# A change to a kernel

A Trainium2 kernel in raw Bass. Each change is traced through the code before it is run; then its result is given, and at the end why.

## The inputs

From the reference program:

~~~python
D_MODEL = 1024
BATCH = 1
SEQ = 512
DEPTH = 2
N_MIXERS = 2
N_HGRN_LAYERS = (DEPTH + 1) // 2
N_DSA_LAYERS = DEPTH // 2
HGRN_EXPAND = 128
HGRN_HEADS = D_MODEL // HGRN_EXPAND
HGRN_DK = HGRN_EXPAND
HGRN_DV = D_MODEL // HGRN_HEADS
HGRN_CHUNK = 32
ATT_HEADS = 16
ATT_HEAD_DIM = D_MODEL // ATT_HEADS
ATT_KV_HEADS = 2
ATT_GROUP = ATT_HEADS // ATT_KV_HEADS
IDX_HEADS = 8
IDX_HEAD_DIM = 64
TOPK_MAX = 256
Q_BLOCK = 128
DSA_SPLITS = (ATT_HEADS * ATT_HEAD_DIM, ATT_KV_HEADS * ATT_HEAD_DIM, ATT_KV_HEADS * ATT_HEAD_DIM,
              IDX_HEADS * IDX_HEAD_DIM, IDX_HEAD_DIM, IDX_HEADS)
DSA_IN_WIDTH = sum(DSA_SPLITS)
REL_BUCKETS = 32
REL_MAX_DIST = 128
D_FF = 2816
CONV_WIDTH = 3
EPS = 1e-6
NEG_BIG = -1e30
TINY = 1e-30
N_MIXERS_2 = 3
GRID_W = 64
N_HEADS = 16
HEAD_DIM = D_MODEL // N_HEADS
N_KV_HEADS = 4
ROPE_THETA = 10000.0
HY_ORDER = 2
HY_EMB_DIM = 33
HY_FILTER_WIDTH = 64
HY_FAST_DECAY = 0.3
HY_SLOW_DECAY = 1.5
HY_TARGET = 1e-2
S5_GROUP = 16
def setup_inputs(seed=0):
    out = dict(first_inputs(seed))
    for name, value in second_inputs(seed + 1).items():
        if name != "x":
            out[name + "_2"] = value
    return out
def setup_inputs(seed=0):
    import zlib
    import numpy as np
    out = dict(_drawn_inputs(seed))
    spreads = {}
    factors = {'rel_bias': 4.501,
     'ffn_conv_b': 3.834,
     'norm1_g_2': 4.652,
     'norm2_g_2': 6.547,
     'final_g_2': 2.957,
     'attn_q_gain_2': 8.0,
     'attn_k_gain_2': 8.0,
     'hy_conv_b_2': 4.749,
     'hy_f_b1_2': 4.105,
     'hy_f_b2_2': 3.017,
     'hy_f_freq_2': 8.0,
     'ffn_conv_b_2': 8.0}
    for name, (base, spread) in spreads.items():
        noise = np.random.default_rng([zlib.crc32(name.encode()), seed]).standard_normal(out[name].shape)
        drawn = base * np.exp(spread * noise) if base else spread * noise
        out[name] = __import__('jax').numpy.asarray(drawn.astype(out[name].dtype))
    for name, factor in factors.items():
        out[name] = (out[name] * factor).astype(out[name].dtype)
    return out
~~~

## The kernel

This version passes the check below. Parts that the changes do not touch are left out, as marked.

~~~python
import math
from contextlib import ExitStack
import numpy as np
import concourse.bass as bass
from concourse import mybir
F = mybir.dt.float32
R = mybir.dt.float32r
ALU = mybir.AluOpType
ACTF = mybir.ActivationFunctionType
AX_X = mybir.AxisListType.X
MUL, ADD, SUB = ALU.mult, ALU.add, ALU.subtract
L = 512
D = 1024
NT = D // 128
DFF = 2816
CW = 2048
NRAW, NW = 3, 3
# ... lines 18 to 27 left out
STAT, OB, HB = 7, 3, 7
# ... lines 29 to 50 left out
def _vec_layout():
    at = 0
    for name, n in (
        ("attn_norm", 16), ("ffn_norm", 16), ("final_norm", 8), ("gate_norm", 1), ("lower", 8),
# ... lines 55 to 62 left out
def shape_constants():
# ... lines 64 to 100 left out
    deltas = np.abs(np.linspace(math.log(1e-2) / 1.5, math.log(1e-2) / 0.3, D, dtype=f32))
    decay = np.exp(-tl[:, None] * deltas[None, :]).astype(f32)
    c["decay"] = decay[order].reshape(4, 128, D).transpose(1, 0, 2)
# ... lines 104 to 113 left out
    def then_inc(self, sem, by):
        return self
# ... lines 116 to 120 left out
    def wait_ge(self, sem, value):
        if self.e is not None and self.seen.get(sem, 0) < value:
            self.seen[sem] = value
            self.e.wait_ge(sem, value)
# ... lines 125 to 131 left out
    def activation(self):
        return self.e.activation if self.e else nothing
# ... lines 134 to 140 left out
    def tensor_tensor(self):
        return self.e.tensor_tensor if self.e else nothing
# ... lines 143 to 172 left out
class Signals:
# ... lines 174 to 176 left out
    def mark(self, name, *events, by=1):
        self.total[name] = self.total.get(name, 0) + by
        for event in events:
            self.value[event] = (name, self.total[name])
        self.newest[name.split("_")[0]] = (name, self.total[name])
        return (self.handles[name] if self.handles else None), by
    def end(self, engine, stage):
        self.value["end", stage, engine] = self.newest[engine]
    def at(self, *event):
        if self.counted is None:
            return None, 0
        name, value = self.counted[event]
        return self.handles[name], value
def stream_plan(A):
# ... lines 191 to 195 left out
        placed, at = [], 0
# ... lines 197 to 216 left out
    for j in range(4):
        w(("hgrn", "i", j), cols(hw, 2048 + 256 * j, 256))
    for j in range(4):
        w(("hgrn", "g", j), cols(hw, 3072 + 256 * j, 256))
    for h in range(8):
        w(("hgrn", "fq", h), cols(hw, 1024 + 128 * h, 128), cols(hw, 128 * h, 128))
    dense("hgrn", "out", A["hgrn_w_out"][0])
# ... lines 224 to 252 left out
    for it in items:
        late = it["i"] >= first_after
        it["r"], it["w"] = it["i"] % NRAW, (it["i"] + late) % NW
# ... lines 256 to 260 left out
def build(nc, A, out):
    ctx = ExitStack()
    with ctx:
# ... lines 264 to 267 left out
        ps = [ctx.enter_context(nc.psum_tensor(f"ps{b}", [128, 512], F)) for b in range(8)]
        x = sb([128, NT, L])
        hh, hl = sb([128, NT, L], R), sb([128, NT, L], R)
        raw = [sb([128, CW]) for _ in range(NRAW)]
        wh = [sb([128, CW], R) for _ in range(NW)]
        wl = [sb([128, CW], R) for _ in range(NW)]
        vec = sb([128, NVEC])
        ident, ones = sb([128, 128]), sb([128, 128])
        sq = [sb([128, L]) for _ in range(2)]
# ... lines 277 to 279 left out
        eps, warm = sb([128, 1]), sb([128, 1])
# ... lines 281 to 283 left out
        cact = sb([128, 8])
# ... lines 285 to 287 left out
        with ExitStack() as st:
            xt = sb([128, 4, D], stack=st)
            oh, relb, bv = sb([32, 640], stack=st), sb([32, 16], stack=st), sb([16, 640], stack=st)
        with ExitStack() as st:
            H = Memory()
            H.I = sb([128, 4, D], stack=st)
# ... lines 294 to 342 left out
        with ExitStack() as st:
            ot = sb([128, 4, D], stack=st)
        items = {it["key"]: it for it in stream_plan(A)}
        by_number = sorted(items.values(), key=lambda it: it["i"])
        def v(name, i=0, n=1):
            a, m = VEC[name]
            assert i + n <= m
            return vec[:, a + i:a + i + n]
# ... lines 351 to 354 left out
        hold = (fw["i"] + 2) % NW
# ... lines 356 to 368 left out
        Y.ef, Y.tv = [sq[0], sq[1]], [ht[0], ht[1]]
# ... lines 370 to 390 left out
        mark, at = signals.mark, signals.at
        def pe_program(pe):
            mark, at, end = signals.mark, signals.at, signals.end
            freed = [None] * 8
            def wait_bank(b):
                for event in freed[b] or ():
# ... lines 397 to 410 left out
            def project(sem, key, banks, done, then, tile=None, ready=None, rows=None):
# ... lines 412 to 419 left out
                for k in rows:
                    for event in ready(k):
                        pe.wait_ge(*at(*event))
                    for j, bk in enumerate(banks):
# ... lines 424 to 426 left out
                        if last:
                            m.then_inc(*mark(sem, done[j], *([("used", key)] if j == 1 else [])))
                            freed[bk] = then[j]
            def project_tokens(key, c0, n, o, tt, ready):
# ... lines 431 to 433 left out
                for k in range(NT):
                    for event in ready(k):
                        pe.wait_ge(*at(*event))
                    m = product(o, [((hh[:, k, c], hl[:, k, c]), (a[:, k, c0:c0 + n], b[:, k, c0:c0 + n]))], k == 0, k == NT - 1)
# ... lines 438 to 451 left out
            def normalise(stage, i):
                freed[STAT] = [("rms", stage)]
                spread(STAT, i, ("wide", stage), ("spread", stage))
                freed[STAT] = [("t", stage, 7)]
            def residual(sem, r, keys, banks, ready, tile=None, stats=True, gain=False):
# ... lines 457 to 460 left out
                if stats:
                    kinds = (0, 1) if gain else (0,)
                    for i in kinds:
                        if i == 0:
                            wait_bank(STAT)
                        pe.wait_ge(*at("sum", r, i, 5))
                        token_sums(STAT, rb[i], ones[:, 0:1], i == 0, False, to=4 * i)
                        pe.wait_ge(*at("sq", r, i, 6))
                        token_sums(STAT, (ht if i else sq)[0], ones[:, 0:1], False, False, to=4 * i).then_inc(
                            *mark("pe_stat", ("sq_used", r, i, 6)))
                    for i in kinds:
                        pe.wait_ge(*at("sq", r, i, 7))
                        token_sums(STAT, (ht if i else sq)[1], ones[:, 0:1], False, True, to=4 * i).then_inc(
                            *mark("pe_stat", ("sq_used", r, i, 7), *([("stat", r)] if i == kinds[-1] else [])))
            def begin():
                pe.wait_ge(*at("onehot"))
                pe.wait_ge(*at("rel_bias"))
                for i in range(2):
                    pe.matmul(ps[5 + i][0:16, 0:320], relb[:, :], oh[:, 320 * i:320 * i + 320], start=True, stop=True).then_inc(
                        *mark("pe_begin", ("bias_mm", i)))
                    freed[5 + i] = [("bias", i)]
                pe.wait_ge(*at("ones"))
                pe.wait_ge(*at("ident"))
                for j in range(NT + 2):
                    if j >= 2:
                        pe.wait_ge(*at("sq0", j - 2))
                        token_sums(STAT, sq[j % 2], ones[:, 0:1], j == 2, j == NT + 1).then_inc(
                            *mark("pe_begin", ("sq0_used", j - 2), *([("stat", 0)] if j == NT + 1 else [])))
                    if j >= NT:
                        continue
                    b = j % 4
                    wait_bank(b)
                    for t in range(4):
                        pe.wait_ge(*at("xt", t))
                        m = pe.transpose(ps[b][:, 128 * t:128 * t + 128], xt[:, t, 128 * j:128 * j + 128], ident[:, :])
                    m.then_inc(*mark("pe_begin", ("x_turned", j)))
                    freed[b] = [("x", 0, j)]
            def hgrn():
                kw = dict(skip_group_check=True)
                ready = lambda k: [("h", "hgrn", k, "hi"), ("h", "hgrn", k, "lo")]
                for c in range(4):
                    key = ("hgrn", "i", c)
                    a, b = w_views(items[key])
                    wait_weights(key)
                    for tt in range(4):
                        wait_bank(tt)
                    for k in range(NT):
                        for event in ready(k):
                            pe.wait_ge(*at(*event))
                        for tt in range(4):
                            t = slice(128 * tt, 128 * tt + 128)
                            m = product(ps[tt][:, 0:256], [((hh[:, k, t], hl[:, k, t]), (a[:, k, :], b[:, k, :]))], k == 0, k == NT - 1)
                            if k == NT - 1:
                                m.then_inc(*mark("pe_hgrn", ("i_mm", c, tt), *([("used", key)] if tt == 3 else [])))
                                freed[tt] = [("i", c, tt)]
                for c in range(4):
                    project("pe_hgrn", ("hgrn", "g", c), (0, 1) if c % 2 else (2, 3), [("g_mm", 2 * c + i) for i in range(2)],
                            [[("g", 2 * c + i)] for i in range(2)], ready=ready)
                def head(h, rows):
                    project("pe_hgrn", ("hgrn", "fq", h), (0, 1), [("f_mm", h), ("q_mm", h)], [[("k_raw", h)], [("q", h)]], ready=ready, rows=rows)
                def scores(h, n, bk):
                    wait_bank(bk)
                    i = h % 2
                    if n is None:
                        pe.wait_ge(*at("q", h))
                        pe.wait_ge(*at("k", h))
                        a_, b_ = H.K[i], H.Q[i]
                    else:
# ... lines 529 to 542 left out
                    freed[bk] = [("collect", h, n)]
                def values(h):
# ... lines 545 to 562 left out
                    freed[OB] = [("o", h)]
                def head_sums(h):
                    wait_bank(HB)
                    pe.wait_ge(*at("o2", h))
                    token_sums(HB, sq[h % 2], ones[:, 0:1], True, True).then_inc(*mark("pe_hgrn", ("o2_sum", h)))
                    freed[HB] = [("rms", "head", h)]
                def head_spread(h):
                    spread(HB, (h + 1) % 2, ("wide", "head", h), ("spread", "head", h))
                    freed[HB] = [("m", h)]
                head(0, None)
                n_level = 0
                for h in range(8):
                    for i, n in enumerate(ORDER):
                        if h < 7 and i < NT:
# ... lines 577 to 586 left out
                residual("pe_hgrn", 1, [("hgrn", "out", j) for j in range(4)], ((2, 3), (4, 5)),
                         lambda k: [("h", "mix", k, "hi"), ("h", "mix", k, "lo")])
                end("pe", "hgrn")
            def ffn(n):
# ... lines 591 to 609 left out
                def down(gi):
# ... lines 611 to 613 left out
                    residual(sem, r0 + gi, [(stage, "down", gi, j) for j in range(4)], ((0, 1), (4, 5)),
                             lambda k: [("a", n, t0 + k, "hi"), ("a", n, t0 + k, "lo")],
                             tile=lambda k: (N.ah[:, (t0 + k) % ACT_RING, :], N.al[:, (t0 + k) % ACT_RING, :]),
                             stats=last, gain=n == 1)
# ... lines 618 to 629 left out
                if n in ADA:
                    ada_finish(ADA[n][2])
                    freed[6] = [("mod", n)]
                end("pe", stage)
            def attend(units, logits, value, o_of, M, s_ready, o_done):
# ... lines 635 to 637 left out
                for i in range(n + lag + 1):
                    u = i - lag
                    if 0 <= u < n:
# ... lines 641 to 647 left out
                        freed[b] = [("pt", s_ready, u)]
                    if i < n:
# ... lines 650 to 652 left out
                        freed[b] = [("logits_read", s_ready, i)]
# ... lines 654 to 675 left out
            def dsa():
# ... lines 677 to 685 left out
                for k in range(NT):
                    for o, c in ((ps[4][:, :], slice(0, 128)), (ps[5][0:8, :], slice(128, 136))):
                        m = product(o, [((a[:, k, c], b[:, k, c]), (hh[:, k, :], hl[:, k, :]))], k == 0, k == NT - 1)
                        if k == NT - 1:
                            m.then_inc(*mark("pe_dsa", *([("ki_mm",)] if c.start == 0 else [("wi_mm",), ("used", key)])))
                freed[4] = [("ki",)]
# ... lines 692 to 696 left out
                freed[5] = [("wi",)]
# ... lines 698 to 701 left out
                for tt in range(1, 4):
                    keys = 128 * (tt + 1)
                    for h in range(8):
# ... lines 705 to 709 left out
                        freed[b] = [("relu", n)]
# ... lines 711 to 716 left out
                freed[2] = [("dv",)]
# ... lines 718 to 729 left out
                freed[5], freed[6] = ([("h", "dsa_o", j, "hi"), ("h", "dsa_o", j, "lo")] for j in (6, 7))
# ... lines 731 to 733 left out
            def end_and_modulated():
                freed[STAT] = [("r2",)]
                spread(STAT, 1, ("wide", "attn", 1), ("spread", "attn"))
                spread(6, 0, ("wide", "attn", 0), ("spread", "final"))
                freed[STAT] = [("t", "attn", 7)]
                freed[6] = [("x", 9, 7)]
            def attention():
                ready = lambda k: [("h", "attn", k, "hi"), ("h", "attn", k, "lo")]
                waiting = dict(middle=[], end=[])
                def rotate_middle(n):
# ... lines 744 to 748 left out
                    token_sums(b1, sq[n % 2], T.pairs[:, :], True, True).then_inc(*mark("pe_attn", ("rot_sum", n)))
                    freed[b1] = [("rms", "rot", n)]
# ... lines 751 to 753 left out
                    freed[b2] = [("rot_sin", n)]
                def rotate_end(n):
                    b1 = ((4, 5), (6, 7))[n % 2][0]
                    spread(b1, n % 2, ("wide", "rot", n), ("spread", "rot", n))
                    freed[b1] = [("rot", n)]
# ... lines 759 to 768 left out
                for tt in range(4):
# ... lines 770 to 773 left out
                    freed[b] = [("av", tt)]
# ... lines 775 to 790 left out
                freed[5], freed[6] = ([("h", "attn_o", j, "hi"), ("h", "attn_o", j, "lo")] for j in (6, 7))
# ... lines 792 to 794 left out
            def hyena():
                ready = lambda k: [("h", "hy", k, "hi"), ("h", "hy", k, "lo")]
                for c in range(12):
                    project("pe_hy", ("hy", "in", c), ((0, 1), (2, 3))[c % 2], [("u_mm", 2 * c + i) for i in range(2)],
                            [[("u", 2 * c + i)] for i in range(2)], ready=ready)
                    if c in (3, 6):
# ... lines 801 to 810 left out
                        freed[4] = [("a_read", c // 6)]
                fwh, fwl = w_views(fw)
                ivh, ivl = w_views(iv)
                def filters(i):
                    for lt in range(4):
# ... lines 816 to 821 left out
                        freed[b] = [("filter", i, lt)]
                def filter_norm(i):
# ... lines 824 to 829 left out
                    freed[7] = [("norm", i)]
                def transform(name, i, ft, srcs):
                    wait_weights(("hy", "fw"))
                    for half, b in enumerate(((4, 5), (0, 1))[ft]):
# ... lines 834 to 840 left out
                        freed[b] = [(name, i, ft, "even" if half == 0 else "all")]
# ... lines 842 to 845 left out
                def tokens(i):
                    cq = i % 4
                    for half in range(2):
# ... lines 849 to 857 left out
                        freed[b] = [("z", i, half, "lo")]
                def invert(i):
                    wait_weights(("hy", "iv"))
                    for ft in range(2):
                        pe.wait_ge(*at("y", i, ft, "hi"))
                        pe.wait_ge(*at("y", i, ft, "lo"))
                        for ct in range(2):
# ... lines 865 to 873 left out
                            if ft == 1:
                                m.then_inc(*mark("pe_hy", ("out_mm", i, ct), *([("used", ("hy", "iv"))] if i == 7 and ct == 1 else [])))
                                freed[b] = [("conv_read", i, ct)]
# ... lines 877 to 908 left out
            def finish():
                freed[STAT] = [("rms", "final2")]
                spread(STAT, 1, ("wide", "final2"), ("spread", "final2"))
                for tt in range(4):
                    for half in range(2):
# ... lines 914 to 920 left out
                        freed[b] = [("out", tt, half)]
            begin()
            end("pe", "begin")
            normalise("hgrn", 0)
            hgrn()
            normalise("ffn0", 1)
            ffn(0)
            normalise("dsa", 0)
            dsa()
            normalise("ffn1", 1)
# ... lines 931 to 933 left out
            normalise("ffn2", 0)
            ffn(2)
            normalise("hy", 1)
            hyena()
            normalise("ffn3", 0)
            ffn(3)
            finish()
        def act_program(act):
# ... lines 942 to 945 left out
            def split(number):
                if number >= len(by_number):
                    return
                it = by_number[number]
                n, w = it["kt"] * it["n"], it["w"]
                act.wait_ge(*at("raw", it["key"]))
                if it["special"]:
                    act.wait_ge(*at("w_free", it["key"]))
                elif it["before"] is not None:
                    act.wait_ge(*at("used", by_number[it["before"]]["key"]))
                act.activation(wh[w][:, 0:n], raw[it["r"]][:, 0:n], ACTF.Copy).then_inc(*mark("act_hi", ("hi", it["key"])))
            def ahead(key):
                split(items[key]["i"] + NW)
            def rms(i, heads, bank, n, done, name):
                w = 4 * heads
                act.wait_ge(*at(*done))
                act.activation(rc[i][:, 0:w], ps[bank][:, 0:w], ACTF.Sqrt, bias=eps[:, 0:1], scale=1.0 / n).then_inc(*mark("act_stat", name))
            def shifted(stage, shift):
                for j in range(NT):
                    t = ht[j % 2]
                    if shift is None:
                        act.wait_ge(*at("t", stage, j))
                        m = act.activation(hh[:, j, :], t[:, :], ACTF.Copy)
                    else:
                        act.wait_ge(*at("t", stage, j))
                        m = act.activation(hh[:, j, :], t[:, :], ACTF.Identity, bias=mod[:, shift + j:shift + j + 1])
                    m.then_inc(*mark("act_h", ("h", stage, j, "hi")))
            def normalise(stage, i, r, shift=None):
                rms(i, 1, STAT, D, ("stat", r), ("rms", stage))
                shifted(stage, shift)
            def squares(r, j, gain):
                if j == 4:
                    act.activation(warm[:, :], eps[:, :], ACTF.Sqrt).then_inc(*mark("act_stat"))
                for i in ((0, 1) if gain else (0,)):
                    g = v("final_norm", j) if i else 1.0
                    act.wait_ge(*at("x", r, j))
                    if j == 0:
                        dst = rb[i]
                    else:
                        dst = (ht if i else sq)[j % 2]
                        if j >= 3:
                            act.wait_ge(*at("sum", r, i, j - 2))
                    act.activation(dst[:, :], x[:, j, :], ACTF.Square, scale=g).then_inc(*mark("act_sq", ("sq", r, i, j)))
            def residual(r, keys, stats=True, gain=False):
                for n in range(4):
                    if stats:
                        squares(r, 2 * n, gain)
                        squares(r, 2 * n + 1, gain)
                    ahead(keys[n])
            def begin():
# ... lines 996 to 1005 stand in the diff
                act.activation(lbt[:, 1, :], lbt[:, 0, :], ACTF.Exp).then_inc(*mark("act_hgrn", ("lb", 1)))
                for c in range(4):
                    for tt in range(4):
                        act.wait_ge(*at("i_mm", c, tt))
                        act.copy(H.I[:, tt, 256 * c:256 * c + 256], ps[tt][:, 0:256]).then_inc(*mark("act_hgrn", ("i", c, tt)))
                    ahead(("hgrn", "i", c))
                act.wait_ge(*at("scratch"))
                for c in range(4):
                    for i in range(2):
                        j, b = 2 * c + i, ((0, 1) if c % 2 else (2, 3))[i]
                        act.wait_ge(*at("g_mm", j))
                        act.activation(H.M[:, j, :], ps[b][:, :], ACTF.Sigmoid).then_inc(*mark("act_hgrn", ("sg", j)))
                    ahead(("hgrn", "g", c))
                def head_inputs(h):
                    i = h % 2
                    act.wait_ge(*at("f_mm", h))
                    if h >= 2:
                        act.wait_ge(*at("level", h - 2, 8))
                    act.activation(H.P[i][:, :], ps[0][:, :], ACTF.Sigmoid).then_inc(*mark("act_hgrn", ("f", h)))
                    if h >= 2:
                        act.wait_ge(*at("scores", h - 2, None))
                    act.activation(H.K[i][:, :], ps[0][:, :], ACTF.Sigmoid, scale=-1.0).then_inc(*mark("act_hgrn", ("k_raw", h)))
                    act.wait_ge(*at("q_mm", h))
                    act.copy(H.Q[i][:, :], ps[1][:, :]).then_inc(*mark("act_hgrn", ("q", h)))
                    act.wait_ge(*at("lb", 5))
                    act.wait_ge(*at("k_raw", h))
                    act.activation(H.K[i][:, :], H.K[i][:, :], ACTF.Copy, scale=lbt[:, 3, h:h + 1]).then_inc(*mark("act_hgrn", ("k", h)))
                def head_rms(h):
                    rms((h + 1) % 2, 1, HB, 128, ("o2_sum", h), ("rms", "head", h))
# ... lines 1035 to 1041 left out
                ahead(("hgrn", "fq", 0))
                for h in range(8):
# ... lines 1044 to 1054 left out
                    act.activation(sq[i][:, :], ps[OB][:, :], ACTF.Square).then_inc(*mark("act_hgrn", ("o2", h)))
                    if h >= 2:
                        act.wait_ge(*at("m_o", h - 2))
                    else:
                        act.wait_ge(*at("h", "hgrn", 6 + h, "lo"))
                    act.activation(ht[i][:, :], ps[OB][:, :], ACTF.Copy, scale=v("gate_norm")).then_inc(*mark("act_hgrn", ("o", h)))
                    if h < 7:
                        ahead(("hgrn", "fq", h + 1))
                head_rms(7)
                act.wait_ge(*at("spread", "head", 7))
                for j in range(NT):
                    act.wait_ge(*at("m", j))
                    act.activation(hh[:, j, :], H.M[:, j, :], ACTF.Copy).then_inc(*mark("act_h", ("h", "mix", j, "hi")))
                residual(1, [("hgrn", "out", j) for j in range(4)])
                end("act", "hgrn")
# ... lines 1070 to 1081 left out
            def ffn(n, before):
# ... lines 1083 to 1088 left out
                def conv(cv, tile, b, dst, name):
                    wt, bias = cv
                    act.activation(dst[:, :], ps[b][:, :], ACTF.Identity, bias=bias(tile), scale=wt(offset, tile)).then_inc(
                        *mark("act_ffn", (name + "_0", n, tile)))
                for gi, (p0, p1) in enumerate(GROUPS):
                    for p in range(p0, p1):
                        for i in range(2):
# ... lines 1096 to 1101 left out
                            act.activation(N.sg[i][:, :], N.yg[i][:, :], ACTF.Silu).then_inc(*mark("act_ffn", ("silu", n, t)))
# ... lines 1103 to 1110 left out
                        for i in range(2):
# ... lines 1112 to 1116 left out
                            act.activation(N.ah[:, s, :], N.yu[i][:, :], ACTF.Copy).then_inc(*mark("act_ffn", ("a", n, t, "hi")))
# ... lines 1118 to 1125 left out
                residual(r0 + gi, [(stage, "down", gi, j) for j in range(4)], gain=n == 1)
                end("act", stage)
            def attend(units, M, stage, soften, o_stage):
                n, lag = len(units), len(M.P) - 1
                sem = f"act_{stage}"
                def finish(u):
                    h, tt, keys = units[u]
                    if h % 2 == 1 and tt == 3:
                        j = h // 2
                        act.wait_ge(*at("value", stage, u))
                        act.activation(hh[:, j, :], ps[OBANK[j % 2]][:, :], ACTF.Copy).then_inc(*mark("act_h", ("h", o_stage, j, "hi")))
# ... lines 1137 to 1150 left out
            def dsa(before):
# ... lines 1152 to 1173 left out
                for tt in range(1, 4):
                    keys = 128 * (tt + 1)
                    for h in range(8):
# ... lines 1177 to 1179 left out
                        act.activation(S.relu[n % 2][:, 0:keys], ps[(4, 5, 6)[n % 3]][:, 0:keys], ACTF.Relu).then_inc(
# ... lines 1181 to 1195 left out
                def soften(u):
# ... lines 1197 to 1205 left out
                    act.activation(S.P[k][:, 0:keys], S.Lg[u % 2][:, 0:keys], ACTF.Exp, bias=S.nm[:, c], scale=1.0,
# ... lines 1207 to 1210 left out
            def end_and_modulated():
                r1, r2, t = rc[0][:, 0:4], rc[1][:, 0:4], rc[1][:, 4:8]
                act.wait_ge(*at("stat", 8))
                act.activation(r1, ps[STAT][:, 0:4], ACTF.Sqrt, bias=eps[:, 0:1], scale=1.0 / D).then_inc(*mark("act_stat", ("r1",)))
                act.wait_ge(*at("r2"))
                act.activation(r2, t, ACTF.Sqrt, bias=eps[:, 0:1], scale=1.0 / D).then_inc(*mark("act_stat", ("r2_root",)))
                shifted("attn", 0)
            def attention(before):
                fence(before)
                waiting = []
                def rotate(n, b, gain):
# ... lines 1222 to 1225 left out
                    act.activation(T.qg[i][:, :], ps[b][:, :], ACTF.Copy, scale=gain).then_inc(*mark("act_attn", ("rot_g", n)))
                    if n >= 2:
                        act.wait_ge(*at("rot_sum", n - 2))
                    act.activation(sq[i][:, :], ps[b][:, :], ACTF.Square).then_inc(*mark("act_attn", ("rot_sq", n)))
                def turn(new, banks, gain):
                    for n in waiting:
                        rms(n % 2, 2, ((4, 5), (6, 7))[n % 2][0], 64, ("rot_sum", n), ("rms", "rot", n))
                    waiting[:] = new
                    for i, n in enumerate(new):
                        rotate(n, banks[i], gain)
# ... lines 1236 to 1246 left out
                def soften(u):
# ... lines 1248 to 1251 left out
                    act.activation(T.P[k][:, :], ps[u % 3][:, :], ACTF.Exp, bias=T.nm[:, c], scale=0.125,
# ... lines 1253 to 1256 left out
            def hyena(before):
                fence(before)
                for c in range(12):
                    for i in range(2):
                        t, b = 2 * c + i, ((0, 1), (2, 3))[c % 2][i]
                        act.wait_ge(*at("u_mm", t))
                        act.activation(Y.u[:, t, :], ps[b][:, :], ACTF.Identity, bias=v("hy_cb", t), scale=v("hy_cw", 24 + t)).then_inc(
                            *mark("act_hy", ("u_0", t)))
                    if c in (3, 6):
                        act.wait_ge(*at("angle", c // 6))
                        act.activation(Y.aT[:, :], Y.df[0:64, 0:L], ACTF.Sin).then_inc(*mark("act_hy", ("sine", c // 6)))
                    if c < 11:
                        ahead(("hy", "in", c))
                def filters(i):
                    for name, w, src in (("s", 0, Y.sv), ("d", 1, Y.dv)):
# ... lines 1272 to 1276 left out
                        act.activation(Y.hv[:, w], src, ACTF.Copy).then_inc(*mark("act_hy", ("f" + name, i, "hi")))
                def filter_sizes(i):
                    act.wait_ge(*at("fsv", i))
                    act.wait_ge(*at("fdv", i))
                    act.activation(Y.Fb[:, :, :], Y.Fb[:, :, :], ACTF.Abs).then_inc(*mark("act_hy", ("abs", i)))
# ... lines 1282 to 1288 left out
                def tokens(i):
                    for half in range(2):
# ... lines 1291 to 1296 left out
                        act.activation(Y.hv[:, 2, 2 * half:2 * half + 2], src, ACTF.Copy).then_inc(*mark("act_hy", ("z", i, half, "hi")))
                def y_high(i, ft):
# ... lines 1299 to 1301 left out
                    act.activation(Y.yh[:, ft], Y.A4s[ft], ACTF.Copy).then_inc(*mark("act_hy", ("y", i, ft, "hi")))
                def skip(i):
                    o, cq = divmod(i, 4)
                    for ct in range(2):
# ... lines 1306 to 1309 left out
                        act.activation(Y.tv[ct][:, :], Y.u[:, j, :], ACTF.Copy, scale=v("skip", 8 * o + j)).then_inc(*mark("act_hy", ("skip", i, ct)))
# ... lines 1311 to 1323 left out
                            tokens(i + 1)
                    y_high(i, 1)
                filters(0)
                tokens(0)
                for ft in range(2):
                    transform("KK", 0, ft)
                filter_sizes(0)
                filters(1)
                for i in range(8):
                    convolve(i)
                    if i < 7:
                        skip(i)
                    if i + 2 < 8:
                        filters(i + 2)
                skip(7)
                split(items["hy", "out", 0]["i"])
                for j in range(8):
                    if j == 6:
                        split(items["hy", "out", 1]["i"])
                        split(items["hy", "out", 2]["i"])
                    act.wait_ge(*at("uo", 4 + j // 2, j % 2))
                    act.wait_ge(*at("XX_mm", 7, 1, 1))
                    act.activation(hh[:, j, :], Y.u[:, j, :], ACTF.Copy).then_inc(*mark("act_h", ("h", "hy_o", j, "hi")))
                residual(14, [("hy", "out", j) for j in range(4)])
                end("act", "hy")
            def finish():
                rms(1, 1, STAT, D, ("stat", 17), ("rms", "final2"))
                fence("ffn3")
                for tt in range(4):
# ... lines 1353 to 1361 stand in the diff
            normalise("dsa", 0, 4)
            dsa("ffn0")
            normalise("ffn1", 1, 5)
            ffn(1, "dsa")
            end_and_modulated()
            attention("ffn1")
            normalise("ffn2", 0, 10, 24)
            ffn(2, "attn")
            normalise("hy", 1, 13, 48)
            hyena("ffn2")
            normalise("ffn3", 0, 14, 72)
            ffn(3, "hy")
            finish()
        def dve_program(dve):
            mark, at, end = signals.mark, signals.at, signals.end
            def fence(stage):
                for eng in ("pe", "act", "dve", "pool"):
                    dve.wait_ge(*at("end", stage, eng))
            def step(*name):
                return mark("dve_step", name)
            def split_low(number):
                if number >= len(by_number):
                    return
                it = by_number[number]
                n, w = it["kt"] * it["n"], it["w"]
                dve.wait_ge(*at("hi", it["key"]))
                dve.tensor_tensor(wl[w][:, 0:n], raw[it["r"]][:, 0:n], wh[w][:, 0:n].bitcast(F), SUB).then_inc(*mark("dve_lo", ("lo", it["key"])))
            def ahead(key):
                after = items[key]["i"] + NW
                if after < len(by_number) and not by_number[after]["special"]:
                    split_low(after)
            def low(dst, src, high, sem, name):
                dve.wait_ge(*at(*name, "hi"))
                dve.tensor_tensor(dst, src, high.bitcast(F), SUB).then_inc(*mark(sem, (*name, "lo")))
            def inverse(i, heads, rooted, wide):
                w = 4 * heads
                dve.wait_ge(*at(*rooted))
                dve.reciprocal(rc[i][:, 0:w], rc[i][:, 0:w]).then_inc(*step("inverse", wide))
# ... lines 1400 to 1406 stand in the diff
                    dve.wait_ge(*at("x", r, j))
                    if j >= 2:
                        dve.wait_ge(*at("h", stage, j - 2, "hi"))
                        dve.wait_ge(*at("h", stage, j - 2, "lo"))
                    dve.scalar_tensor_tensor(t[:, :], x[:, j, :], gain(j), ps[STAT][:, :], MUL, MUL).then_inc(*mark("dve_h", ("t", stage, j)))
                    dve.wait_ge(*at("h", stage, j, "hi"))
                    high = hh[:, j, :].bitcast(F)
                    if shift is None:
                        m = dve.tensor_tensor(hl[:, j, :], t[:, :], high, SUB)
# ... lines 1416 to 1424 stand in the diff
                dve.tensor_scalar(g1c[:, :], mod[:, base + 8:base + 16], 1.0, None, ADD).then_inc(*step("g1", stage, 0))
                dve.wait_ge(*at("g1", stage, 0))
                dve.tensor_tensor(g1c[:, :], g1c[:, :], v(gain, 8 * layer, 8), MUL).then_inc(*step("g1", stage, 1))
                dve.wait_ge(*at("g1", stage, 1))
                normalise(stage, i, r, lambda j: g1c[:, j:j + 1], base)
            def residual(r, banks, keys, scale=None):
                for n in range(4):
                    for i in range(2):
                        j, b = 2 * n + i, banks[n % 2][i]
                        dve.wait_ge(*at("res", r, j))
                        dve.wait_ge(*at("x", r - 1, j))
                        if scale is None:
                            m = dve.tensor_tensor(x[:, j, :], x[:, j, :], ps[b][:, :], ADD)
                        else:
                            m = dve.scalar_tensor_tensor(x[:, j, :], ps[b][:, :], mod[:, scale + j:scale + j + 1], x[:, j, :], MUL, ADD)
                        m.then_inc(*mark("dve_x", ("x", r, j)))
                    ahead(keys[n])
            def begin():
                for i in range(2):
                    dve.wait_ge(*at("bias_mm", i))
                    dve.tensor_copy(bv[:, 320 * i:320 * i + 320], ps[5 + i][0:16, 0:320]).then_inc(*mark("dve_begin", ("bias", i)))
                dve.wait_ge(*at("vec"))
# ... lines 1447 to 1458 stand in the diff
                dve.tensor_tensor(lbt[:, 0, :], lower, lower, SUB).then_inc(*mark("dve_hgrn", ("lb", 0)))
                dve.wait_ge(*at("lb", 1))
                dve.reciprocal(lbt[:, 0, :], lbt[:, 1, :]).then_inc(*mark("dve_hgrn", ("lb", 2)))
                dve.wait_ge(*at("lb", 2))
                dve.tensor_tensor(lbt[:, 1, :], lbt[:, 1, :], lbt[:, 0, :], MUL).then_inc(*mark("dve_hgrn", ("lb", 3)))
                dve.wait_ge(*at("lb", 3))
                dve.tensor_tensor(lbt[:, 2, :], lbt[:, 1, :], lbt[:, 1, :], SUB).then_inc(*mark("dve_hgrn", ("lb", 4)))
                dve.wait_ge(*at("lb", 4))
                dve.tensor_scalar(lbt[:, 3, :], lbt[:, 2, :], -1.0, 1.0, MUL, ADD).then_inc(*mark("dve_hgrn", ("lb", 5)))
                for c in range(4):
                    ahead(("hgrn", "i", c))
                for c in range(4):
                    for i in range(2):
                        j, b = 2 * c + i, ((0, 1) if c % 2 else (2, 3))[i]
                        dve.wait_ge(*at("sg", j))
                        dve.tensor_tensor(H.M[:, j, :], H.M[:, j, :], ps[b][:, :], MUL).then_inc(*mark("dve_hgrn", ("g", j)))
                    ahead(("hgrn", "g", c))
                def level(h, n):
                    i = h % 2
                    Ev, Qv, Kv, Pv, Xv = (halves(t, n) for t in (H.E[level_slot(h, n)], H.Q[i], H.K[i], H.P[i], H.X[i]))
                    dve.wait_ge(*at("q", h))
                    dve.wait_ge(*at("p", h, n))
                    if (before := level_before(h, n)) is not None:
                        dve.wait_ge(*at("scores", *before))
                    dve.tensor_tensor(Ev[:, :, 1, :], Qv[:, :, 1, :], Pv[:, :, 1, :], MUL).then_inc(*mark("dve_level", ("level_q", h, n)))
                    dve.wait_ge(*at("k", h))
                    dve.wait_ge(*(at("x_one", h) if n == 0 else at("decay", h, n)))
                    dve.tensor_tensor(Ev[:, :, 0, :], Kv[:, :, 0, :], Xv[:, :, 0, :], MUL).then_inc(*mark("dve_level", ("level", h, n)))
                    if n < 8:
# ... lines 1488 to 1519 left out
                def head_inverse(h):
                    inverse((h + 1) % 2, 1, ("rms", "head", h), ("wide", "head", h))
                for h in range(8):
# ... lines 1523 to 1528 left out
                    for k, n in enumerate(ORDER):
# ... lines 1530 to 1535 left out
                        if k == 4:
                            ahead(("hgrn", "fq", h))
# ... lines 1538 to 1543 left out
                for j in range(NT):
                    low(hl[:, j, :], H.M[:, j, :], hh[:, j, :], "dve_h", ("h", "mix", j))
                residual(1, ((2, 3), (4, 5)), [("hgrn", "out", j) for j in range(4)])
                end("dve", "hgrn")
            def ffn(n, before):
# ... lines 1549 to 1562 left out
                def ada(slot):
                    if n not in ADA:
                        return
                    for k in ada_steps(n, slot):
# ... lines 1567 to 1569 left out
                        if f == 0:
                            if b >= 2:
                                dve.wait_ge(*at("ada_sum", n, b - 2))
                            dve.wait_ge(*at("cact"))
                            m = dve.tensor_scalar(a, w[:, :], cact[:, 0:1], None, MUL)
                        else:
                            dve.wait_ge(*at("ada", n, k - 1))
                            m = dve.scalar_tensor_tensor(a, w[:, :], cact[:, f:f + 1], a, MUL, ADD)
# ... lines 1578 to 1697 left out
            def end_and_modulated():
# ... lines 1699 to 1708 left out
                dve.tensor_tensor(t, ps[STAT][:, 4:8], r1, MUL).then_inc(*step("r2_half"))
# ... lines 1710 to 1720 left out
                shifted("attn", 8, lambda j: g1c[:, j:j + 1], 0)
                dve.wait_ge(*at("spread", "final"))
                for j in range(NT):
                    dve.scalar_tensor_tensor(x[:, j, :], x[:, j, :], v("final_norm", j), ps[6][:, :], MUL, MUL).then_inc(*mark("dve_x", ("x", 9, j)))
            def attention(before):
                fence(before)
                waiting = dict(middle=[], end=[])
                def rotate_middle(n):
                    i = n % 2
                    b2 = ((4, 5), (6, 7))[i][1]
                    inverse(i, 2, ("rms", "rot", n), ("wide", "rot", n))
# ... lines 1732 to 1770 left out
            def hyena(before):
# ... lines 1772 to 1916 left out
                sizes(0)
                filter_norm(0)
                filters(1)
                for i in range(8):
                    if 0 < i < 7:
                        invert(i - 1)
                    convolve(i)
                    if i + 2 < 8:
                        filters(i + 2)
                split_low(items["hy", "out", 0]["i"])
                for j in (0, 2, 4):
                    dve.wait_ge(*at("h", "hy_o", j, "hi"))
                    dve.tensor_tensor(hl[:, j, :], Y.u[:, j, :], hh[:, j, :].bitcast(F), SUB).then_inc(*mark("dve_h", ("h", "hy_o", j, "lo")))
                invert(7)
                split_low(items["hy", "out", 1]["i"])
                split_low(items["hy", "out", 2]["i"])
                dve.wait_ge(*at("h", "hy_o", 6, "hi"))
                dve.tensor_tensor(hl[:, 6, :], Y.u[:, 6, :], hh[:, 6, :].bitcast(F), SUB).then_inc(*mark("dve_h", ("h", "hy_o", 6, "lo")))
                residual(14, ((2, 3), (4, 5)), [("hy", "out", j) for j in range(4)], scale_of("hy"))
                end("dve", "hy")
            def finish():
                inverse(1, 1, ("rms", "final2"), ("wide", "final2"))
                dve.wait_ge(*at("spread", "final2"))
                for j in range(NT):
                    dve.wait_ge(*at("x", 17, j))
                    dve.scalar_tensor_tensor(x[:, j, :], x[:, j, :], v("final2", j), ps[STAT][:, :], MUL, MUL).then_inc(*mark("dve_x", ("x", 18, j)))
                fence("ffn3")
                for tt in range(4):
                    dve.wait_ge(*at("out_turned", tt, 1))
# ... lines 1946 to 1952 stand in the diff
            normalise("dsa", 0, 4, lambda j: v("attn_norm", 8 + j))
            dsa("ffn0")
            normalise("ffn1", 1, 5, lambda j: v("ffn_norm", 8 + j))
            ffn(1, "dsa")
            end_and_modulated()
            attention("ffn1")
            modulated("ffn2", 0, 10, 0, "norm2", 3)
            ffn(2, "attn")
            modulated("hy", 1, 13, 1, "norm1", 0)
            hyena("ffn2")
            modulated("ffn3", 0, 14, 1, "norm2", 3)
            ffn(3, "hy")
            finish()
        def pool_program(pool):
            mark, at, end = signals.mark, signals.at, signals.end
            def fence(stage):
                for eng in ("pe", "act", "dve", "pool"):
                    pool.wait_ge(*at("end", stage, eng))
            def low(dst, src, high, sem, name):
                pool.wait_ge(*at(*name, "hi"))
                pool.tensor_tensor(dst, src, high.bitcast(F), SUB).then_inc(*mark(sem, (*name, "lo")))
            def residual(r, gain=False):
                for j in range(1, NT - 2):
                    for i in ((0, 1) if gain else (0,)):
                        pool.wait_ge(*at("sq", r, i, j))
                        pool.wait_ge(*(at("sum", r, i, j - 1) if j > 1 else at("sq", r, i, 0)))
                        pool.tensor_tensor(rb[i][:, :], rb[i][:, :], (ht if i else sq)[j % 2][:, :], ADD).then_inc(
                            *mark("pool_sum", ("sum", r, i, j)))
            def begin():
                pool.memset(ones[:, :], 1.0).then_inc(*mark("pool_begin", ("ones",)))
                pool.memset(eps[:, :], EPS).then_inc(*mark("pool_begin", ("eps",)))
            def hgrn():
# ... lines 1985 to 1993 left out
                end("pool", "hgrn")
            def ffn(n, before):
                fence(before)
                residual(FFN_R[n] + len(GROUPS) - 1, gain=n == 1)
# ... lines 1998 to 2053 left out
            hgrn()
            ffn(0, "hgrn")
# ... lines 2056 to 2061 left out
        def sp_program(sp):
# ... lines 2063 to 2092 left out
            weights(0, NRAW + NW)
# ... lines 2094 to 2099 left out
            weights(NRAW + NW, w0 + 6)
# ... lines 2101 to 2164 left out
def lay_out(inputs):
# ... lines 2166 to 2170 left out
    parts = {
        "attn_norm": by_feature("attn_norm"), "ffn_norm": by_feature("ffn_norm"), "final_norm": by_feature("final_norm"),
# ... lines 2173 to 2184 left out
def kernel(**inputs):
# ... lines 2186 to 2192 left out
    out = nc.dram_tensor("out_0", (1, L, D), F, kind="ExternalOutput").ap()
# ... lines 2194 to 2196 left out
~~~

## The check

Each version is built for the chip and then run in the instruction-level simulator with its race detector on. The run must end, and the outputs must be finite and agree with the reference within bounds. A version can fail by a data race, a semaphore race, a deadlock, NaN or inf, wrong values, a read of memory that it has not written, or a refusal by the build. The simulator fills memory that was never written with NaN and refuses most reads of bytes that still belong to an earlier tile.

## Change 1, to the kernel above

~~~diff
--- before.py
+++ after.py
@@ -996,10 +996,17 @@
                 act.dma_start(oh[:, :], A["c_onehot"]).then_inc(*mark("ld_onehot", ("onehot",), by=16))
                 act.dma_start(relb[:, :], A["rel_bias"]).then_inc(*mark("ld_relb", ("rel_bias",), by=16))
                 act.dma_start(vec[:, :], A["vec"]).then_inc(*mark("ld_vec", ("vec",), by=16))
-                for n in range(NW):
-                    split(n)
                 act.wait_ge(*at("eps"))
                 act.wait_ge(*at("vec"))
+                act.activation(cact[:, :], v("c", 0, 8), ACTF.Silu).then_inc(*mark("act_stat", ("cact",)))
+                act.activation(warm[:, :], eps[:, :], ACTF.Sqrt).then_inc(*mark("act_stat"))
+                for j in range(NT):
+                    act.wait_ge(*at("x", 0, j))
+                    if j >= 2:
+                        act.wait_ge(*at("sq0_used", j - 2))
+                    act.activation(sq[j % 2][:, :], x[:, j, :], ACTF.Square).then_inc(*mark("act_begin", ("sq0", j)))
+                    if j == 3:
+                        split(0)
             def hgrn():
                 fence("begin")
                 act.wait_ge(*at("lb", 0))
@@ -1353,9 +1360,11 @@
                     act.wait_ge(*at("out_turned", tt, 0))
                     act.copy(ot[:, tt, 0:512], ps[(2 * tt) % 4][:, :]).then_inc(*mark("act_end", ("out", tt, 0)))
             begin()
-            act.activation(cact[:, :], v("c", 0, 8), ACTF.Silu).then_inc(*mark("act_stat", ("cact",)))
             end("act", "begin")
-            normalise("hgrn", 0, 0)
+            rms(0, 1, STAT, D, ("stat", 0), ("rms", "hgrn"))
+            split(1)
+            shifted("hgrn", None)
+            split(2)
             hgrn()
             normalise("ffn0", 1, 1)
             ffn(0, "hgrn")
@@ -1400,7 +1409,7 @@
                 dve.wait_ge(*at("inverse", wide))
                 dve.tensor_copy(rb[i][:, :].rearrange("p (c f) -> p c f", c=w),
                                 rc[i][:, 0:w].unsqueeze(2).broadcast_to([128, w, 128 // heads])).then_inc(*mark("dve_stat", wide))
-            def shifted(stage, r, gain, shift):
+            def shifted(stage, r, gain, shift, within=None):
                 dve.wait_ge(*at("spread", stage))
                 for j in range(NT):
                     t = ht[j % 2]
@@ -1416,9 +1425,11 @@
                     else:
                         m = dve.scalar_tensor_tensor(hl[:, j, :], t[:, :], mod[:, shift + j:shift + j + 1], high, ADD, SUB)
                     m.then_inc(*mark("dve_h", ("h", stage, j, "lo")))
-            def normalise(stage, i, r, gain, shift=None):
+                    if j == 1 and within:
+                        within()
+            def normalise(stage, i, r, gain, shift=None, within=None):
                 inverse(i, 1, ("rms", stage), ("wide", stage))
-                shifted(stage, r, gain, shift)
+                shifted(stage, r, gain, shift, within)
             def modulated(stage, i, r, layer, gain, first):
                 base = 48 * layer + 8 * first
                 dve.wait_ge(*at("mod", 2 if layer else 1))
@@ -1447,12 +1458,7 @@
                 for j in range(NT):
                     dve.wait_ge(*at("x_turned", j))
                     dve.tensor_copy(x[:, j, :], ps[j % 4][:, :]).then_inc(*mark("dve_x", ("x", 0, j)))
-                    dve.wait_ge(*at("x", 0, j))
-                    if j >= 2:
-                        dve.wait_ge(*at("sq0_used", j - 2))
-                    dve.tensor_tensor(sq[j % 2][:, :], x[:, j, :], x[:, j, :], MUL).then_inc(*mark("dve_begin", ("sq0", j)))
-                for n in range(2):
-                    split_low(n)
+                split_low(0)
             def hgrn():
                 split_low(2)
                 lower = v("lower", 0, 8)
@@ -1946,7 +1952,7 @@
                     dve.tensor_copy(ot[:, tt, 512:1024], ps[(2 * tt + 1) % 4][:, :]).then_inc(*mark("dve_end", ("out", tt, 1)))
             begin()
             end("dve", "begin")
-            normalise("hgrn", 0, 0, lambda j: v("attn_norm", j))
+            normalise("hgrn", 0, 0, lambda j: v("attn_norm", j), within=lambda: split_low(1))
             hgrn()
             normalise("ffn0", 1, 1, lambda j: v("ffn_norm", j))
             ffn(0, "hgrn")
~~~

### Trace

1. The diff, in order.
 - ACT `begin`: the `for n in range(NW): split(n)` loop goes. Added are the `cact` Silu, a `warm` Sqrt, eight Squares of `x[:, j, :]` into `sq[j % 2]` on `act_begin` with event `("sq0", j)`, and `split(0)` after j = 3.
 - ACT main: the `cact` line leaves its place after `begin()`. `normalise("hgrn", 0, 0)` becomes `rms`, `split(1)`, `shifted`, `split(2)`.
 - DVE `shifted`/`normalise`: optional `within`, called after j = 1.
 - DVE `begin`: the squares and their waits go; the loop over `split_low(0)`, `split_low(1)` becomes `split_low(0)`.
 - DVE main: `split_low(1)` runs as `within` of the hgrn normalise.

2. `cact` and `warm`. The Silu reads `v("c", 0, 8)` inside `vec`, and `act.wait_ge(*at("vec"))` stands just above. The Sqrt reads `eps`, written by Pool under `("eps",)` and waited on as well. `warm` is written and never read in the printed lines. `cact` keeps event `("cact",)`, and `ada` waits on it. `act_stat` now counts cact = 1, warm = 2, rms hgrn = 3. Every one is an ACT increment, and the values come from `mark`, so later waits are recounted. Only one engine raises that semaphore.

3. Who now provides `sq0`? PE says `pe.wait_ge(*at("sq0", j - 2))`. The name is marked once, on `act_begin`, with values 1 to 8. By hand:
 - j = 0: ACT waits for `("x", 0, 0)`, writes `sq[0]`, value 1.
 - j = 1: `sq[1]`, value 2.
 - j = 2: `x 0 2`, then `sq0_used 0`. PE's trip 2 waits for sq0 value 1 and sums `sq[0]`, so the overwrite of `sq[0]` follows the read.
 - j = 5: `sq0_used 3`, raised in PE's trip 5, guards `sq[1]`.
 - j = 7: `sq0_used 5`, PE's trip 7. PE trips 8 and 9 sum squares 6 and 7; the latter raises `("stat", 0)`.
 Both slots are closed against write-after-read. Each read waits for its own value.

4. Can that triangle lock? PE trip j needs sq0 j-2, and for its bank the copy `("x", 0, j-4)`. DVE's copy j needs only `x_turned j`. ACT's square j needs copy j and PE trip j. At trip 6 PE needs sq0 4, which needs x 0 4 from trip 4 and `sq0_used 2`, also from trip 4. All are behind trip 6, so the order advances.

5. `split(0)` between squares 3 and 4. It waits for `raw` item 0, an SP load. Could SP be holding the xt or weight loads for something ACT has not done? The SP body before `weights(0, NRAW + NW)` is left out. Items 0 to 2 fill three empty raw slots. Item 3 reuses `raw[0]` and must follow the reads for hi 0 and lo 0. In the old program lo 0 came after all eight DVE copies, so the xt loads could not stand behind item 3 there either. The new hi 0 needs squares 0 to 3, hence x 0 3, which needs the xt loads and no later weight. No cycle appears.

6. DVE's tail in `begin`: `split_low(0)` waits for `hi` 0. ACT raises it after square 3, which depends on copy 3, already done. All eight copies are ahead of this DVE wait, so ACT's squares 4 to 7 are not starved.

7. Removed DVE waits. The `at("x", 0, j)` wait served the removed multiply. The next DVE read of `x` is in `shifted`, which has `dve.wait_ge(*at("x", r, j))` with r = 0. PE's bank reuse goes by `freed[b] = [("x", 0, j)]`, unchanged. ACT's read of `x` has its own wait. The next DVE writes of `x`, in `residual(1, ...)`, wait for `("res", 1, j)`. That comes from projections fed by the whole hgrn stage, with ACT's `h` writes after its squares in FIFO order and `stat 0` downstream of them.

8. Weight items 1 and 2. ACT: rms waits for `("stat", 0)`, writes `rc[0]`, then `split(1)` needs raw 1, an initial load. Then `shifted` waits for `t hgrn 0`. DVE: `inverse` needs rms, already issued before the split; PE spreads; DVE writes t 0, waits for h hi 0, writes lo 0. After j = 1 it calls `split_low(1)`, waiting for hi 1, which ACT issued ahead of all its `shifted` work. At j = 2 it resumes with t 2. Does DVE's pause block ACT? ACT waits only for t 2, and hi 1 is already done.
 Then `split(2)` follows h hi 7. DVE's `hgrn` begins with `split_low(2)`, whose hi 2 needs t 7, issued before. SP items 4 and 5 wait on lo 1 and lo 2; the normalise depends on neither. A wait on item 2 inside PE comes only at c = 2 of `i`, long after. Closed.

9. Arguments. ACT's helper is `shifted(stage, shift)`, so `shifted("hgrn", None)` takes the Copy branch. `rms(0, 1, STAT, D, ("stat", 0), ("rms", "hgrn"))` is what `normalise` expands to. On DVE, `shifted` receives `within` fifth; other callers leave it None. The lambda calls `split_low(1)` once. Lo events 0, 1, 2 are each marked once, in the order 0, 1, 2.

10. Ends. `end("act", "begin")` takes the newest ACT semaphore: `act_begin` at value 8, since `split(0)` was marked after sq0 3. DVE's end is now `("lo", item 0)`. Does a fence on these lose cover? ACT and DVE are strict FIFO by the Trainium skill's tensor-engine page (TensorE: Matmul & The Clock Gate), and both marks are the last instruction of their stage. The still pending splits 1 and 2 touch only `raw`, `wh` and `wl`, which have hi/lo events. The lines that create the handles are left out; `total` is keyed by whatever name is marked, so the added name is counted like others.

11. Reuse of `sq` in hgrn. ACT's `activation(sq[i], ps[OB], Square)` comes after ACT itself waited for `stat 0`, the completion of PE's last read of both halves. The new square's operands are fp32 in SBUF, legal for ACT. Square of an fp32 value equals the old product to within rounding, so the mean is unchanged for the bounds.

12. Forecast. The riskiest access is ACT overwriting `sq[j % 2]` while PE may still read it; `act.wait_ge(*at("sq0_used", j - 2))` closes it. The interleaved weight splits keep an acyclic order. The remaining doubt lies in the unprinted SP and handle lines. A pass is expected.

Verdict before the run: it passes the check (chance of passing: 90 in 100).

### Result

The version passed the check. It also gave the right result on a Trainium2 chip.

## Why change 1 passed

A near version failed with a data race:

~~~text
PsumBankConflict: PSUM bank conflict (core 0): Activation READ(ps0) and the earlier DVE READ(ps0) both use PSUM bank 0, partitions 0-31, and nothing orders them: the earlier instruction is DVE instruction #3 and engine Activation is only synchronized with DVE instructions through #0.
Prior Instruction I-3866 : DVE TensorCopy wait:S[pe_begin]>=3 out=[dt.float32@sb1_set:[[4096, 128], [1, 512]]] in=[dt.float32@ps0_set:[[512, 128], [1, 512]]]  update:S[dve_x]++1
Current Instruction I-751 : ACT Activation wait:S[pe_begin]>=3 out=[dt.float32@sb16_set:[[512, 128], [1, 512]]] in=[dt.float32@ps0_set:[[512, 128], [1, 512]], 0, 1, 0] func=ActivationFunctionType.Square  update:S[act_begin]++1
~~~

From that version to this one:

~~~diff
--- before.py
+++ after.py
@@ -495,5 +495,5 @@
                         m = pe.transpose(ps[b][:, 128 * t:128 * t + 128], xt[:, t, 128 * j:128 * j + 128], ident[:, :])
                     m.then_inc(*mark("pe_begin", ("x_turned", j)))
-                    freed[b] = [("x", 0, j), ("sq0", j)]
+                    freed[b] = [("x", 0, j)]
             def hgrn():
                 kw = dict(skip_group_check=True)
@@ -1002,8 +1002,8 @@
                 act.activation(warm[:, :], eps[:, :], ACTF.Sqrt).then_inc(*mark("act_stat"))
                 for j in range(NT):
-                    act.wait_ge(*at("x_turned", j))
+                    act.wait_ge(*at("x", 0, j))
                     if j >= 2:
                         act.wait_ge(*at("sq0_used", j - 2))
-                    act.activation(sq[j % 2][:, :], ps[j % 4][:, :], ACTF.Square).then_inc(*mark("act_begin", ("sq0", j)))
+                    act.activation(sq[j % 2][:, :], x[:, j, :], ACTF.Square).then_inc(*mark("act_begin", ("sq0", j)))
                     if j == 3:
                         split(0)
~~~

The easiest place to break was the source of ACT's new square. DVE evacuates each transposed block with `dve.tensor_copy(x[:, j, :], ps[j % 4][:, :])`. ACT waits for that copy with `act.wait_ge(*at("x", 0, j))` and then squares `x[:, j, :]` in SBUF, so ACT never opens `ps[j % 4]`.

The near version waited on `("x_turned", j)` and squared `ps[j % 4]`. In its message both instructions wait for `S[pe_begin]>=3`. Values 1 and 2 are the two `bias_mm` marks and 3 is `("x_turned", 0)`, so the pair is DVE I-3866 and ACT I-751, both reading `ps0` at j = 0. PE's mark released both and nothing ordered one against the other. The message states the rule: two engines, one bank and quadrant, no order. The Trainium skill's PSUM page says the same of the hardware, reads against reads included.

With ACT out of the bank, `freed[b] = [("x", 0, j)]` is enough for PE to reuse it. The near version listed `("sq0", j)` there too: PE came behind both readers, but the readers were not ordered between themselves.

`sq[j % 2]` stays guarded by `sq0_used` j-2. `split(0)`, `split(1)` and `split(2)` come ahead of the matching `split_low` waits without forming a cycle in the printed lines.

The trace in hindsight. Steps 3 and 7 carried the verdict: step 3 the two `sq` slots, step 7 with "ACT's read of `x` has its own wait". The reasons hold, but the trace named the `sq` overwrite as riskiest and never asked whether ACT and DVE could meet in one PSUM bank. Step 11's SBUF operands close that only in passing.

Steps 5 and 8 rested on left-out SP lines and step 10 on left-out handle lines. The simulator pass settles those doubts for this version in the simulator, and the separate chip run gave the right result.

To carry over. When a second engine takes over work on data being evacuated from PSUM, check whether it reads the bank or the SBUF copy. Two readers of one PSUM bank and quadrant on different engines need an order between them, and a bank-free list that makes PE wait for both does not give it.
